# A change to a kernel

A Trainium2 kernel in raw Bass. Each change is traced through the code before it is run; then its result is given, and at the end why.

## The inputs

From the reference program:

~~~python
D_MODEL = 1024
BATCH = 1
SEQ = 512
DEPTH = 2
N_A_LAYERS = DEPTH // 2
N_B_LAYERS = DEPTH - N_A_LAYERS
CONV_KERNEL = 31
HEAD_DIM = 64
N_HEADS = D_MODEL // HEAD_DIM
DILATED_GROUPS = ((128, 1), (512, 4), (2048, 16))
N_DGROUPS = len(DILATED_GROUPS)
GROUP_WIDTH = N_HEADS * HEAD_DIM
BLOCK = 128
ROPE_THETA = 10000.0
N_EXPERT_GROUPS = 4
EXPERTS_PER_GROUP = 4
N_EXPERTS = N_EXPERT_GROUPS * EXPERTS_PER_GROUP
TOP_K_INNER = 2
D_EXPERT = D_MODEL // 2
EPS = 1e-6
kernel_name = "yoco_conformer_dilated_attn_hmoe"
_drawn_inputs = setup_inputs
def setup_inputs(seed: int = 0) -> dict:
    key = jax.random.key(seed)
    ks = jax.random.split(key, 24)
    f32 = jnp.float32
    D = D_MODEL
    def nrm(k, shape, fan_in):
        return jax.random.normal(k, shape, f32) * (fan_in ** -0.5)
    def gain(k, shape):
        return 1.0 + 0.05 * jax.random.normal(k, shape, f32)
    def bias(k, shape):
        return 0.02 * jax.random.normal(k, shape, f32)
    return {
        "x": jax.random.normal(ks[0], (BATCH, SEQ, D), f32),
        "a_norm": gain(ks[1], (N_A_LAYERS, D)),
        "a_w_in": nrm(ks[2], (N_A_LAYERS, D, 2 * D), D),
        "a_b_in": bias(ks[3], (N_A_LAYERS, 2 * D)),
        "a_w_dw": nrm(ks[4], (N_A_LAYERS, CONV_KERNEL, D), CONV_KERNEL),
        "a_b_dw": bias(ks[5], (N_A_LAYERS, D)),
        "a_ln_g": gain(ks[6], (N_A_LAYERS, D)),
        "a_ln_b": bias(ks[7], (N_A_LAYERS, D)),
        "a_w_out": nrm(ks[8], (N_A_LAYERS, D, D), D),
        "a_b_out": bias(ks[9], (N_A_LAYERS, D)),
        "kv_norm": gain(ks[10], (D,)),
        "w_kv": nrm(ks[11], (D, 2 * N_DGROUPS * GROUP_WIDTH), D),
        "b_norm": gain(ks[12], (N_B_LAYERS, D)),
        "b_w_q": nrm(ks[13], (N_B_LAYERS, D, N_DGROUPS * GROUP_WIDTH), D),
        "b_w_o": nrm(ks[14], (N_B_LAYERS, GROUP_WIDTH, D), GROUP_WIDTH),
        "ffn_norm": gain(ks[15], (DEPTH, D)),
        "router_group": nrm(ks[16], (DEPTH, D, N_EXPERT_GROUPS), D),
        "router_expert": nrm(ks[17], (DEPTH, N_EXPERT_GROUPS, D, EXPERTS_PER_GROUP), D),
        "w_gate": nrm(ks[18], (DEPTH, N_EXPERTS, D, D_EXPERT), D),
        "w_up": nrm(ks[19], (DEPTH, N_EXPERTS, D, D_EXPERT), D),
        "w_down": nrm(ks[20], (DEPTH, N_EXPERTS, D_EXPERT, D), D_EXPERT),
        "final_norm": gain(ks[21], (D,)),
    }
def setup_inputs(seed=0):
    import zlib
    import numpy as np
    out = dict(_drawn_inputs(seed))
    spreads = {}
    factors = {'kv_norm': 3.571, 'b_norm': 8.0}
    for name, (base, spread) in spreads.items():
        noise = np.random.default_rng([zlib.crc32(name.encode()), seed]).standard_normal(out[name].shape)
        drawn = base * np.exp(spread * noise) if base else spread * noise
        out[name] = __import__('jax').numpy.asarray(drawn.astype(out[name].dtype))
    for name, factor in factors.items():
        out[name] = (out[name] * factor).astype(out[name].dtype)
    return out
~~~

## The kernel

This version passes the check below. Parts that the changes do not touch are left out, as marked.

~~~python
from contextlib import ExitStack
import concourse.bass as bass
from concourse import mybir
ALU = mybir.AluOpType
ACT = mybir.ActivationFunctionType
AX = mybir.AxisListType.X
F32 = mybir.dt.float32
F32R = mybir.dt.float32r
BF16 = mybir.dt.bfloat16
U16 = mybir.dt.uint16
U32 = mybir.dt.uint32
I32 = mybir.dt.int32
P = 128
D = 1024
T = 512
NT = T // P
KT = D // P
CONV = 31
PAD = CONV - 1
HEAD = 64
NP_HEADS = D // HEAD // 2
NG = 3
E = 16
# ... lines 24 to 28 left out
XB = 8
SLOTS = E + XB
# ... lines 31 to 37 left out
BY_TAPS = (0, 2, 4)
BY_BANDS = (1, 3, 5, 6, 7)
# ... lines 40 to 47 left out
class Steps:
    def __init__(self, eng, sem):
        self.eng, self.sem, self.n, self.base = eng, sem, 0, 0
    def mark(self, ins):
        ins.then_inc(self.sem, 1)
        self.n += 1
    def wait(self, back=0):
        self.eng.wait_ge(self.sem, self.base + self.n - back)
    def step(self, ins):
        self.mark(ins)
        self.wait()
    def enter(self, i, per):
        self.base = i * per + 0
        self.saved, self.per = self.n, per
    def leave(self, trips):
        assert self.n - self.saved == self.per, (self.n - self.saved, self.per)
        self.base = 0
        self.n = self.saved + self.per * trips
class Count:
    def __init__(self, sem, keys, per):
        self.sem = sem
# ... lines 69 to 74 stand in the diff
    y_dram = [nc.dram_tensor(f"y_dram{l}", (2 * T, D), F32).ap() for l in range(2)]
    u_dram = nc.dram_tensor("u_dram", (KT, P, T), F32).ap()
    c_dram = nc.dram_tensor("c_dram", (KT, P, T), F32).ap()
    x_dram = nc.dram_tensor("x_dram", (T, D), F32).ap()
    with ExitStack() as ctx:
        def sb(name, shape, dt=F32):
            return ctx.enter_context(nc.sbuf_tensor(name, shape, dt))
        def sem(name):
            return ctx.enter_context(nc.semaphore(name))
        base = (nc.sbuf_base + 63) // 64 * 64
        def at(name, kib, shape, dt=F32):
            return nc.alloc_sbuf_tensor_at(name, shape, dt, offset=base + int(kib * 1024))
        X = at("X", 0, [P, NT, D])
        HT = at("HT", 16, [P, KT, T])
        HTQ = at("HTQ", 32, [P, KT, T])
        WR = at("WR", 48, [P, 6 * 4096])
        WO = at("WO", 144, [P, KT, D])
        SC = at("SC", 176, [P, 7680])
        ident = at("ident_sb", 206, [P, P])
# ... lines 94 to 97 left out
        idle = at("idle", 207.5625, [P, 1])
# ... lines 99 to 122 left out
        rope_t = at("rope_sb", 192.5, [P, 4, T])
# ... lines 124 to 126 left out
        PS = [ctx.enter_context(nc.psum_tensor(f"PS{b}", [P, 512], F32)) for b in range(8)]
        c16b = c16[:, :].bitcast(BF16)
        ident_b, before_b, ones_b = c16b[:, 0:P], c16b[:, P:2 * P], c16b[:, 2 * P:3 * P]
        HTf = HT[:, :, :].rearrange("p a b -> p (a b)")
        HTQf = HTQ[:, :, :].rearrange("p a b -> p (a b)")
        def cut(buf, at, *dims):
            n = 1
            for d in dims:
                n *= d
            ap = buf[:, at:at + n]
            if len(dims) == 2:
                return ap.rearrange("p (a b) -> p a b", a=dims[0])
            if len(dims) == 3:
                return ap.rearrange("p (a b c) -> p a b c", a=dims[0], b=dims[1])
            if len(dims) == 4:
                return ap.rearrange("p (a b c d) -> p a b c d", a=dims[0], b=dims[1], c=dims[2])
            return ap
# ... lines 144 to 173 left out
        wg = [cut(WR, b * 4096, KT, F) for b in range(2)]
        wu = [cut(WR, (2 + b) * 4096, KT, F) for b in range(2)]
        wd = [cut(WR, (4 + b) * 4096, FT, D) for b in range(2)]
        xg = [cut(SC, b * D, D) for b in range(2)]
        gain_row = cut(SC, 6144, D)
        sil = cut(SC, 4096, F)
        hid = cut(SC, 4608, F)
# ... lines 181 to 187 stand in the diff
            n = 1
            for d in dims:
                n *= d
            ap = cut(HTQf, o, *dims)
            o += n
            return ap.bitcast(dt) if dt != F32 else ap
        fixed = 5632
        def cs(*dims):
# ... lines 196 to 200 left out
            return cut(SC, fixed - n, *dims)
        lg = rs(NT, EG + E)
        RQ = NT * (EG + 1)
# ... lines 204 to 209 stand in the diff
        pick = rs(NT, 1)
        def rs16(n):
            return rs(n // 2).bitcast(BF16)
# ... lines 213 to 219 stand in the diff
        col4 = rs(2 * NT, MAXC)
        col = rs(2 * NT)
        hr = rs(2 * NT, E)
        big = rs16(2 * NT * MAXC * E).rearrange("p (a b c) -> p a b c", a=2 * NT, b=MAXC)
        over = rs(MAXC - 1, E)
        pos = cs(MAXC * E // 2).bitcast(BF16).rearrange("p (a b) -> p a b", a=MAXC)
        nover = rs(1)
        gadd = rs(2 * NT)
# ... lines 228 to 231 left out
        last_i = rs(2, dt=I32)
        two_i = rs(2, dt=I32)
        parity = rs(4)
        slot_ids = rs(SLOTS, dt=U32)
        src_ids = rs(SLOTS, dt=U32)
        rk16 = rs16(2 * NT)
        empty, second, packed_f, dst_f = (rs(SLOTS) for _ in range(4))
# ... lines 239 to 244 stand in the diff
        ties = cs(EG, EG)
        eidx = cs(E)
        assert o <= 4096 and fixed <= 6144
        o = 4096
        def ms(*dims, dt=F32):
            nonlocal o
            n = 1
            for d in dims:
                n *= d
            w = n * mybir.dt.size(dt) // 4
            ap = SC[:, o:o + w]
            o += w
            ap = ap.bitcast(dt) if dt != F32 else ap
            names = "abcd"[:len(dims)]
            return ap if len(dims) == 1 else ap.rearrange(f"p ({' '.join(names)}) -> p {' '.join(names)}", **dict(zip(names, dims)))
# ... lines 260 to 266 stand in the diff
        Kh = [KQ[:, h, :, :] for h in range(2)]
        Qh = [KQ[:, 2 + h, :, :] for h in range(2)]
        Pm = [Pm2[:, h * 1920:(h + 1) * 1920] for h in range(2)]
        masks_b = masks[:, :, :].bitcast(BF16)
        fin_g = cut(WR, 4096, D)
        beats = {(l, stage): [] for l in range(2) for stage in ("rank", "rows")}
        x_in = [sem(f"x_in{n}") for n in range(NT)]
# ... lines 274 to 277 left out
        x_add = Count(sem("x_add"), range(2), [2 * NT] * 2)
        turn_mm = Count(sem("turn_mm"), range(2), [2 * NT] * 2)
        xt_act = Count(sem("xt_act"), range(2), [NT] * 2)
        xt_dve = Count(sem("xt_dve"), range(2), [NT] * 2)
        rt_scaled = Count(sem("rt_scaled"), range(2), [1] * 2)
        rstd_ready = Count(sem("rstd_ready"), range(2), [NT] * 2)
        xn_scaled = Count(sem("xn_scaled"), range(2), [NT] * 2)
        sq_done = Count(sem("sq_done"), norms, [NT] * 5)
        eps_set = sem("eps_set")
        std_ready = Count(sem("std_ready"), norms, [NT] * 5)
        xn_ready = Count(sem("xn_ready"), norms, [NT, NT - 1, NT, NT - 1, 0])
        xT_ready = Count(sem("xT_ready"), norms, [KT, 0, KT, 0, 0])
        ht_act = Count(sem("ht_act"), norms, [KT, 0, 2 * KT, 0, 0])
        ht_dve = Count(sem("ht_dve"), norms, [KT, 0, 2 * KT, 0, 0])
        x_upd = Count(sem("x_upd"), norms, [0, 0, NT, 0, NT])
        v_steps, p_steps = sem("v_steps"), sem("p_steps")
        win_in = [sem(f"win_in{b}") for b in range(2)]
        u_mm, sig_done, glu_done, conv_mm, yph_done = (sem(s) for s in ("u_mm", "sig_done", "glu_done", "conv_mm", "yph_done"))
        lead_done = Count(sem("lead_done"), ("w_in", "w_out"), [KT, KT])
        wil_done, taps_done = sem("wil_done"), sem("taps_done")
# ... lines 298 to 300 left out
        bout_added, mean_mm, ln_d, ln_sq, var_mm = (sem(s) for s in ("bout_added", "mean_mm", "ln_d", "ln_sq", "var_mm"))
        ln_n, silu_done, wout_mm = (sem(s) for s in ("ln_n", "silu_done", "wout_mm"))
        silu_lead, silu_trail = sem("silu_lead"), sem("silu_trail")
        conv_init = sem("conv_init")
# ... lines 305 to 311 stand in the diff
        gexp_done = Count(sem("gexp_done"), L2, [2] * 2)
        both_ready = Count(sem("both_ready"), L2, [1] * 2)
        rank_mm = Count(sem("rank_mm"), L2, [1] * 2)
        routed = Count(sem("routed"), L2, [1] * 2)
        hot_ready = Count(sem("hot_ready"), L2, [1] * 2)
        slots_mm = Count(sem("slots_mm"), L2, [1] * 2)
        scol_done = [sem(f"scol_done{l}") for l in L2]
        dcol_done = [sem(f"dcol_done{l}") for l in L2]
        gathered = [[sem(f"gathered{l}{b}") for b in range(2)] for l in L2]
        xgT_mm = [[sem(f"xgT_mm{l}{b}") for b in range(2)] for l in L2]
        row_in = Count(sem("row_in"), L2, [16] * 2)
        wg_in = [[sem(f"wg_in{l}{b}") for b in range(2)] for l in L2]
        wu_in = [[sem(f"wu_in{l}{b}") for b in range(2)] for l in L2]
        wd_in = [[sem(f"wd_in{l}{b}") for b in range(2)] for l in L2]
        gate_mm = [sem(f"gate_mm{l}") for l in L2]
        up_mm = [sem(f"up_mm{l}") for l in L2]
        hT_mm = [sem(f"hT_mm{l}") for l in L2]
        down_mm = [sem(f"down_mm{l}") for l in L2]
        sil_done = [sem(f"sil_done{l}") for l in L2]
        hid_done = [sem(f"hid_done{l}") for l in L2]
        hidT_done = [sem(f"hidT_done{l}") for l in L2]
        y_done = [sem(f"y_done{l}") for l in L2]
        gh_done, gl_done, uh_done, ul_done, xh_done, xl_done, y_free = (
            [sem(f"{name}{l}") for l in L2] for name in ("gh_done", "gl_done", "uh_done", "ul_done", "xh_done", "xl_done", "y_free"))
        y_stored = [[sem(f"y_stored{l}{b}") for b in range(2)] for l in L2]
        att_const, masks_in = sem("att_const"), sem("masks_in")
# ... lines 338 to 340 left out
        rope_ab_done, hi_done, oTh_done, oTl_done, x_spilled = (sem(s) for s in ("rope_ab_done", "hi_done", "oTh_done", "oTl_done", "x_spilled"))
        rope_done, v_done = (sem(s) for s in ("rope_done", "v_done"))
# ... lines 343 to 348 stand in the diff
            return ap.rearrange("p (s t) -> p s t", s=PH)
        block = ctx.enter_context(nc.Block())
        @block.sync
        def _(sp):
            for n in range(NT):
                sp.dma_start(X[:, n, :], x[0, n * P:(n + 1) * P, :]).then_inc(x_in[n], 16)
# ... lines 355 to 362 left out
            sp.wait_ge(u_mm, KT)
            sp.wait_ge(taps_done, len(BY_TAPS))
            sp.dma_start(WO[:, 0:KT // 2, :], a["w_out"][:, 0:KT // 2, :]).then_inc(wout_in[0], 16)
            sp.wait_ge(conv_in[0], (len(BY_BANDS) + 1) // 2 * PH * 16)
# ... lines 367 to 371 left out
            sp.dma_start(gain_row, a["ffn_norm"][0].to_broadcast([P, D])).then_inc(row_in.sem, 16)
            def moe_sp(l):
# ... lines 374 to 393 left out
                if l == 1:
                    expert_load(1, E + 1, 1, wd, "w_down", wd_in)
# ... lines 396 to 402 stand in the diff
                        j = sp.value_load(blk_e[0:1, bass.ds(2 * i + b, 1)], min_val=0, max_val=E - 1) + l * E
                        for dst, name, s, used in ((wg, "w_gate", wg_in, gate_mm), (wu, "w_up", wu_in, up_mm), (wd, "w_down", wd_in, down_mm)):
                            sp.wait_ge(used[l], uses + b)
                            expert_load(l, j, b, dst, name, s)
                with sp.Fori(1, last) as i:
                    expert_loads(i, (0, 1), 2 * i - 1)
                expert_loads(last, (0,), 2 * before + 1)
                with sp.If(two > 0):
                    expert_loads(last, (1,), 2 * before + 1)
# ... lines 412 to 422 stand in the diff
            for m in range(NU):
                unit(a["w_qkv"][m], m)
            sp.dma_start(rope_t[:, :, :], a["rope"]).then_inc(att_const, 16)
            for n in range(NT):
                sp.wait_ge(x_upd.sem, x_upd.at("kv", n + 1))
                sp.dma_start(x_dram[n * P:(n + 1) * P, :], X[:, n, :]).then_inc(x_spilled, 16)
            sp.wait_ge(xT_ready.sem, xT_ready.at("kv", KT))
            sp.dma_start(masks[:, :, :].rearrange("p a b -> p (a b)"), a["masks"]).then_inc(masks_in, 16)
            with sp.Fori(0, NP_HEADS - 1) as i:
                for u in range(9):
                    sp.wait_ge(wl_done, 9 * i + (u + 1))
                    unit(a["w_qkv"][bass.ds(9 * i + (u + NU), 1), :, :].rearrange("e p n -> (e p) n"), u % NU)
            def last_units(ms):
                for m in ms:
# ... lines 437 to 443 left out
            for n in range(NT - 1):
                sp.dma_start(X[:, n, :], x_dram[n * P:(n + 1) * P, :]).then_inc(x_in[n], 16)
            last_units(range(9 * NP_HEADS + NU, 9 * NP_HEADS + KT))
            sp.wait_ge(unit_mm, 9 * NP_HEADS + 1)
            sp.dma_start(X[:, NT - 1, :], x_dram[(NT - 1) * P:, :]).then_inc(x_in[NT - 1], 16)
            sp.wait_ge(oT_done, 2 * NP_HEADS)
            sp.dma_start(rt.rearrange("p a b -> p (a b)"), a["router"][1]).then_inc(rt_in.sem, 16)
            sp.dma_start(gain_row, a["ffn_norm"][1].to_broadcast([P, D])).then_inc(row_in.sem, 16)
# ... lines 452 to 457 left out
        def _(pool):
# ... lines 459 to 462 left out
            nc.gpsimd.memset(onesf, 1.0 / D).then_inc(conv_init, 1)
# ... lines 464 to 469 left out
            for n in range(NT):
                nc.gpsimd.tensor_tensor(X[:, n, :], X[:, n, :], b_out_sb, ALU.add).then_inc(bout_added, 1)
            def moe_pool(l):
# ... lines 473 to 476 left out
                nc.gpsimd.iota(seq_i, pattern=[[1, P]], base=0, channel_multiplier=0).then_inc(iota_done.sem, 1)
                nc.gpsimd.iota(part_i, pattern=[[0, 2 * NT]], base=0, channel_multiplier=1).then_inc(iota_done.sem, 1)
# ... lines 479 to 481 left out
                    pool.wait_ge(xn_scaled.sem, xn_scaled.at(l, n + 1))
                    nc.gpsimd.tensor_tensor(rows, rows, gain_row, ALU.mult).then_inc(xn_ready.sem, 1)
# ... lines 484 to 490 stand in the diff
                        pool.wait_ge(xgT_mm[l][b], n)
                        pool.wait_ge(scol_done[l], 2 * n + (b - 1))
                    if b > 0 or not isinstance(n, int) or n > 0:
                        nc.gpsimd.tensor_tensor(idle[:, :], ident[:, 0:1], ident[:, 0:1], ALU.mult)
                    pool.indirect_dma_start(xg[b], None, xn_dram[l], bass.IndirectOffsetOnAxis(ap=scol[b], axis=0),
                                            bounds_check=T - 1, oob_is_err=False).then_inc(gathered[l][b], 16)
                def scatter(b, n):
                    nc.gpsimd.tensor_copy(dcol[b], slot_ids[:, bass.ds(2 * n + b, 1)]).then_inc(dcol_done[l], 1)
                    pool.wait_ge(y_done[l], 2 * n + (b + 2))
                    pool.wait_ge(dcol_done[l], 2 * n + (b + 1))
                    nc.gpsimd.tensor_tensor(idle[:, :], ident[:, 0:1], ident[:, 0:1], ALU.mult)
                    pool.indirect_dma_start(y_dram[l], bass.IndirectOffsetOnAxis(ap=dcol[b], axis=0), yst[b], None,
                                            bounds_check=2 * T - 1, oob_is_err=False).then_inc(y_stored[l][b], 16)
                pool.wait_ge(src_ready.sem, src_ready.at(l, 1))
                for b in range(2):
# ... lines 506 to 513 stand in the diff
                    nc.gpsimd.tensor_tensor(spare[:, 7:8], ident[:, 0:1], ident[:, 0:1], ALU.mult).then_inc(y_free[l], 1)
                def pair(i, more):
                    if not isinstance(i, int):
                        stored(i)
                    for b in range(2):
                        if more:
                            pool.wait_ge(gathered[l][b], (i + 2) * 16)
                            gather(b, i + 2)
                        scatter(b, i)
# ... lines 523 to 536 stand in the diff
            steps.step(nc.gpsimd.memset(KQ[HEAD:P, :, :, :], 0.0))
            for h in range(2):
                steps.step(nc.gpsimd.memset(Kh[h][HEAD:HEAD + 1, :, :], 1.0))
            pool.wait_ge(x_spilled, NT * 16)
            steps.step(nc.gpsimd.memset(QKh[HEAD:P, :, :, :].bitcast(F32), 0.0))
            nc.gpsimd.memset(idle[:, :], 0.0).then_inc(att_init, 1)
            def turning_sums(i):
                for t in range(6):
# ... lines 545 to 548 left out
                    for h in range(2):
                        rows = slice(h * HEAD, (h + 1) * HEAD)
                        to, cos, sin = dst[h][0:HEAD, g, :], rope_ab[rows, 2 * (t % 2), :], rope_ab[rows, 2 * (t % 2) + 1, :]
                        if g > 0:
                            to = to.rearrange("p (n t) -> p t n", n=NT)
                            cos, sin = (ap.rearrange("p (t n) -> p t n", n=NT) for ap in (cos, sin))
                        nc.gpsimd.tensor_tensor(to, cos, sin, ALU.add).then_inc(rope_done, 1)
# ... lines 556 to 560 left out
        def _(act):
            act.dma_start(ident[:, :], a["ident"]).then_inc(const_in, 16)
# ... lines 563 to 565 left out
            act.dma_start(b_out_sb, a["b_out"].to_broadcast([P, D])).then_inc(bout_in, 16)
            act.dma_start(rt.rearrange("p a b -> p (a b)"), a["router"][0]).then_inc(rt_in.sem, 16)
            def norm_act(k):
                def square(n):
                    if k == "a":
                        act.wait_ge(x_in[n], 16)
                    else:
                        act.wait_ge(x_upd.sem, x_upd.at(k, n + 1))
                    nc.scalar.activation(XN[k][:, n, :], X[:, n, :], ACT.Square, accum_out=ss[:, n:n + 1]).then_inc(sq_done.sem, 1)
# ... lines 575 to 687 left out
            def rows_norm_act(l):
# ... lines 689 to 698 left out
                def scale(n):
                    act.wait_ge(rstd_ready.sem, rstd_ready.at(l, n + 1))
                    nc.scalar.activation(XN[k][:, n, :], X[:, n, :], ACT.Copy, scale=rstd[:, n:n + 1]).then_inc(xn_scaled.sem, 1)
# ... lines 702 to 711 left out
            def moe_act(l):
# ... lines 713 to 716 left out
                def lead(src, dst, w_in, done, n):
                    act.wait_ge(w_in, n * 16)
                    for q in range(2):
                        kts = slice(q * KT // 2, (q + 1) * KT // 2)
                        nc.scalar.activation(dst[:, kts, :], src[:, kts, :], ACT.Copy).then_inc(done, 1)
# ... lines 722 to 725 left out
                def up_lead(b, n, used):
                    if used is not None:
                        act.wait_ge(up_mm[l], used)
                    lead(wu[b], wuh, wu_in[l][b], uh_done[l], n)
                def rows_lead(b, n):
                    act.wait_ge(xgT_mm[l][b], n)
                    for q in range(2):
                        nc.scalar.activation(xgh[b][:, 4 * q:4 * q + 4, :], PS[ROW_BANKS[b][q]][:, :].rearrange("p (a b) -> p a b", a=4),
                                             ACT.Copy).then_inc(xh_done[l], 1)
# ... lines 735 to 739 left out
                two = act.value_load(two_i[0:1, 0:1], min_val=0, max_val=1)
                last = act.value_load(last_i[0:1, 0:1], min_val=E // 2 - 1, max_val=(E + XB) // 2 - 1)
                def pair(i, more):
                    def silu_gate(b):
                        act.wait_ge(gate_mm[l], 2 * i + (b + 1))
# ... lines 745 to 754 stand in the diff
                        up_lead(1, i + 1, 2 * i + 1)
                        silu_gate(1)
# ... lines 757 to 762 left out
                    else:
                        with act.If(two > 0):
# ... lines 765 to 772 stand in the diff
                pair(last, False)
            moe_act(0)
            def leading(s, n, m, used):
# ... lines 776 to 778 left out
                nc.scalar.activation(wh[:, s, :], wraw[:, s, :], ACT.Copy).then_inc(wh_done, 1)
            norm_act("kv")
            def pair_act(i):
                def copy_leading(h):
# ... lines 783 to 790 left out
                    if h == 0:
# ... lines 792 to 794 left out
                        nc.scalar.activation(QKh[0:HEAD, 1, 2, :], Kh[h][0:HEAD, 2, :], ACT.Copy).then_inc(hi_done, 1)
                    else:
                        nc.scalar.activation(QKh[0:HEAD, 1, :, :], Kh[h][0:HEAD, :, :], ACT.Copy).then_inc(hi_done, 1)
                for u in range(9):
                    g = u - 6
                    if g >= 0:
# ... lines 801 to 803 left out
                        nc.scalar.activation(vT[:, :], PS[2 + g % 2][:, :], ACT.Copy).then_inc(vT_done, 1)
# ... lines 805 to 809 left out
                    if g >= 0:
                        act.wait_ge(v_mm, 3 * i + (g + 1))
                        nc.scalar.activation(Vs[:, g, :, :, 0:HEAD], PS[2 + g % 2][:, :].rearrange("p (n h d) -> p n h d", n=NT, h=2),
                                             ACT.Copy).then_inc(v_done, 1)
                if isinstance(i, int):
                    act.wait_ge(oT_done, 2)
                    nc.scalar.activation(oT0h[:, :], oT[:, 0, :], ACT.Copy).then_inc(oTh_done, 1)
# ... lines 817 to 837 left out
        def _(dve):
# ... lines 839 to 844 left out
            def norm_dve(k, update=None):
                if update:
                    update(0)
                for n in range(NT):
                    if update and n + 1 < NT:
                        update(n + 1)
                    one = slice(n, n + 1)
                    dve.wait_ge(std_ready.sem, std_ready.at(k, n + 1))
                    steps.step(V.reciprocal(rstd[:, one], rstd[:, one]))
                    if k == "out":
                        if n == 0:
                            dve.wait_ge(fin_in, 16)
                        V.scalar_tensor_tensor(XN[k][:, n, :], X[:, n, :], rstd[:, one], fin_g, ALU.mult, ALU.mult).then_inc(y_ready, 1)
                    else:
                        V.tensor_scalar(XN[k][:, n, :], X[:, n, :], rstd[:, one], None, ALU.mult).then_inc(xn_ready.sem, 1)
                if k == "out":
                    return
                if k == "kv":
                    trailing(0, 1)
                    for n, (q, kt) in enumerate(KV_ORDER):
                        if n in (6, 10):
                            trailing(n // 4, n // 4 + 1)
                        dst, hi, v = (HQl, HQh, V_NORM["q"]) if q else (HTl, HTh, V_NORM["kv"])
                        dve.wait_ge(ht_act.sem, ht_act.at(k, n + 1))
                        V.scalar_tensor_tensor(dst[:, kt, :], PS[kt][:, :], vn[:, v + kt:v + kt + 1], hi[:, kt, :].bitcast(F32),
                                               ALU.mult, ALU.subtract).then_inc(ht_dve.sem, 1)
                elif k == "a":
                    for kt in range(KT):
                        if kt == 2:
                            trailing_in(0)
                        dve.wait_ge(ht_act.sem, ht_act.at(k, kt + 1))
                        V.scalar_tensor_tensor(turned(HTal[:, kt, :]), in_phases(PS[kt][:, :]), vn[:, V_NORM[k] + kt:V_NORM[k] + kt + 1],
                                               turned(HTh[:, kt, :].bitcast(F32)), ALU.mult, ALU.subtract).then_inc(ht_dve.sem, 1)
# ... lines 878 to 966 left out
            for c in range(KT):
                V.tensor_tensor(HTQ[:, c, :], HTQ[:, c, :], PS[4][:, :], ALU.subtract).then_inc(ln_d, 1)
# ... lines 969 to 973 left out
            dve.wait_ge(var_mm, KT)
            V.tensor_scalar(lnstd, PS[5][:, :], EPS, None, ALU.add).then_inc(ln_d, 1)
            dve.wait_ge(ln_sq, KT + 1)
            steps.step(V.reciprocal(lnstd, lnstd))
            dve.wait_ge(ln_d, KT)
            for c in range(KT + 2):
                if c < KT:
                    V.tensor_tensor(HTQ[:, c, :], HTQ[:, c, :], lnstd, ALU.mult).then_inc(ln_n, 1)
# ... lines 982 to 986 left out
            def rows_norm_dve(l, mm):
                def add(n, h):
                    dve.wait_ge(mm, 2 * n + h + 1)
                    V.tensor_tensor(X[:, n, h * 512:(h + 1) * 512], X[:, n, h * 512:(h + 1) * 512], PS[2 * n + h][:, :], ALU.add).then_inc(x_add.sem, 1)
# ... lines 991 to 1004 left out
                add(NT - 1, 0)
                copy_turned(NT - 2)
                add(NT - 1, 1)
                copy_turned(NT - 1)
                invert(NT - 1)
                dve.wait_ge(row_in.sem, row_in.at(l, 16))
# ... lines 1011 to 1020 stand in the diff
            def routing_tables(l):
                dve.wait_ge(rt_in.sem, rt_in.at(l, 16))
                gain = vn[:, V_NORM[f"f{l}"]:V_NORM[f"f{l}"] + KT]
                V.tensor_tensor(rt, rt, gain.rearrange("p (a o) -> p a o", o=1).to_broadcast([P, KT, EG + E]), ALU.mult).then_inc(rt_scaled.sem, 1)
                steps.step(V.memset(ties, 0.0))
# ... lines 1026 to 1037 left out
                dve.wait_ge(iota_done.sem, iota_done.at(l, 2))
# ... lines 1039 to 1042 left out
            def routing(l):
# ... lines 1044 to 1063 left out
                steps.wait()
# ... lines 1065 to 1085 left out
                steps.wait()
# ... lines 1087 to 1102 left out
                steps.wait(2)
                steps.step(V.tensor_tensor(packed_f, packed_f, low, ALU.add))
                steps.step(V.tensor_tensor(dst_f, packed_f, empty, ALU.add))
                V.tensor_tensor(scol2, dst_f[:, 0:2], second[:, 0:2], ALU.add).then_inc(src_ready.sem, 1)
# ... lines 1107 to 1120 left out
                steps.mark(V.tensor_copy(blk_e[:, E:E + XB], blk_f))
                beat(l, "rows")
                for q in range(4):
                    steps.mark(V.tensor_scalar(half4[:, q:q + 1], nover, float(2 * q), None, ALU.is_gt))
                    steps.mark(V.tensor_scalar(parity[:, q:q + 1], nover, float(2 * q), None, ALU.is_equal))
                steps.wait()
                beat(l, "rows")
# ... lines 1128 to 1137 stand in the diff
                steps.step(V.tensor_scalar(gden, pick, 1.0, None, ALU.add))
                steps.step(V.tensor_tensor(gsum, gsum, gden, ALU.mult))
                steps.step(V.reciprocal(wt[0], gsum))
                steps.step(V.tensor_tensor(wt[1], wt[0], pick, ALU.mult))
            def moe_dve(l):
# ... lines 1143 to 1152 left out
                def rows_trail(b, m):
                    for q in range(2):
                        dve.wait_ge(xh_done[l], 2 * m + (q + 1))
                        ins = V.tensor_tensor(xgl[b][:, 4 * q:4 * q + 4, :], PS[ROW_BANKS[b][q]][:, :].rearrange("p (a b) -> p a b", a=4),
# ... lines 1157 to 1161 left out
                two = dve.value_load(two_i[0:1, 0:1], min_val=0, max_val=1)
                last = dve.value_load(last_i[0:1, 0:1], min_val=E // 2 - 1, max_val=(E + XB) // 2 - 1)
# ... lines 1164 to 1169 stand in the diff
                        dve.wait_ge(up_mm[l], 2 * i + (b + 1))
                        V.tensor_tensor(hid, PS[1][:, :], sil, ALU.mult).then_inc(hid_done[l], 1)
# ... lines 1172 to 1176 left out
                    if more:
# ... lines 1178 to 1184 left out
                        copy_hidT(1)
                        up_trail(0, 2 * i + 2)
# ... lines 1187 to 1212 stand in the diff
                for t in range(6):
                    tab = 2 if t < 3 else 0
# ... lines 1215 to 1221 left out
                    for q in range(4):
                        s, d = 32 * (q ^ 1), 32 * q
                        ins = V.tensor_tensor(rope_ab[d:d + 32, 2 * (t % 2) + 1, :], src[s:s + 32, :], rope_t[s:s + 32, tab + 1, :], ALU.mult)
# ... lines 1225 to 1227 left out
                def maxima(h):
# ... lines 1229 to 1236 left out
                    steps.wait()
                    V.tensor_tensor(NM[:, 4:8], NM[:, 4:8], NM[:, 8:12], ALU.min).then_inc(max_done, 1)
                def maxima_row(h):
# ... lines 1240 to 1243 left out
                    V.tensor_tensor(Qh[h][HEAD:HEAD + 1, 1:, :].rearrange("p g (n t) -> p g n t", n=NT),
                                    PS[1][0:1, :].rearrange(one, o=1, n=NT).to_broadcast([1, NG - 1, NT, P]),
                                    rowt[0:1, :].rearrange(one, o=1, n=NT).to_broadcast([1, NG - 1, NT, P]), ALU.min).then_inc(row_done, 1)
# ... lines 1247 to 1255 left out
                for h in range(2):
# ... lines 1257 to 1260 left out
                    V.tensor_tensor(oT[h * HEAD:(h + 1) * HEAD, bass.ds(i, 1), :].rearrange("p a b -> p (a b)"), O[0:HEAD, :], inv, ALU.mult).then_inc(oT_done, 1)
# ... lines 1262 to 1275 left out
                V.tensor_tensor(WBl[:, c - half, :], wraw[:, m % NU, :], WBh[:, c - half, :].bitcast(F32), ALU.subtract).then_inc(wl_done, 1)
            routing_tables(1)
# ... lines 1278 to 1285 stand in the diff
            def norm_pe(k):
                for n in range(NT):
                    pe.wait_ge(xn_ready.sem, xn_ready.at(k, n + 1))
                    for kt in range(KT):
                        ins = M.transpose(PS[kt][:, n * P:(n + 1) * P], XN[k][:, n, kt::KT], ident[:, :])
                        if n == NT - 1:
                            ins.then_inc(xT_ready.sem, 1)
            def project_out(l, mm, tile_ready, row_used, rows, weights):
                def products(c, n, h):
                    hi, lo = rows(c, slice(n * P, (n + 1) * P))
# ... lines 1296 to 1431 left out
            def moe_pe(l):
# ... lines 1433 to 1446 left out
                two = pe.value_load(two_i[0:1, 0:1], min_val=0, max_val=1)
                last = pe.value_load(last_i[0:1, 0:1], min_val=E // 2 - 1, max_val=(E + XB) // 2 - 1)
# ... lines 1449 to 1463 left out
                def pair(i, more):
# ... lines 1465 to 1477 left out
                    def up(b):
                        if b == 0:
                            pe.wait_ge(xl_done[l], 2 * i + 2)
                        project(PS[1][:, :], b, 2 * i + b, wuh, wul[b], ul_done[l]).then_inc(up_mm[l], 1)
# ... lines 1482 to 1486 left out
                    def down(b):
                        pe.wait_ge(wd_in[l][b], (i + 1) * 16)
                        pe.wait_ge(hidT_done[l], 2 * i + (b + 1))
                        pe.wait_ge(y_done[l], 2 * i + (b + 1))
# ... lines 1491 to 1505 left out
                        down(1)
                    else:
# ... lines 1508 to 1519 stand in the diff
            moe_pe(0)
            norm_pe("kv")
            def prepared(q, kt):
                pe.wait_ge(ht_dve.sem, ht_dve.at("kv", KV_ORDER.index((q, kt)) + 1))
            def pair_pe(i):
# ... lines 1525 to 1528 left out
                for t in range(6):
                    hi, lo, g = (HQh, HQl, t) if t < 3 else (HTh, HTl, t - 3)
                    if t == 3:
                        pe.wait_ge(ht_act.sem, ht_act.at("kv", 2 * KT))
                        pe.wait_ge(ht_dve.sem, ht_dve.at("kv", 2 * KT))
# ... lines 1534 to 1666 left out
def constants():
    import numpy as np
    i, j = np.arange(P)[:, None], np.arange(P)[None, :]
    ident = np.eye(P, dtype=np.float32)
# ... lines 1671 to 1683 left out
    rope = np.stack([cos, sin * sign, cos * scale, sin * sign * scale], 1)
    return {"ident": ident, "c16": c16, "masks": masks, "rope": np.ascontiguousarray(rope, np.float32)}
def lay_out(i):
# ... lines 1687 to 1710 left out
    kv = f["w_kv"].reshape(P, KT, 2, NG, NP_HEADS, P)
# ... lines 1712 to 1731 left out
~~~

## The check

Each version is built for the chip and then run in the instruction-level simulator with its race detector on. The run must end, and the outputs must be finite and agree with the reference within bounds. A version can fail by a data race, a semaphore race, a deadlock, NaN or inf, wrong values, a read of memory that it has not written, or a refusal by the build. The simulator fills memory that was never written with NaN and refuses most reads of bytes that still belong to an earlier tile. The race detector takes semaphore waits and drains, with what follows from them, as order. Queue order serves between TensorE's matmuls and transposes, except in the row-tile case below; on another engine it does not order a compute instruction's write after an earlier compute instruction's read, whatever the distance. It also counts as data races, when nothing orders them, two engines on one PSUM bank and 32-partition quadrant, reads included; two matmuls from different row tiles of one tiling mode into one bank and quadrant; and two Pool instructions in which different Q7 cores both read or both write the same 16 partitions, the cores being counted from each operand's start partition. A wait on an engine's compute instruction covers its earlier compute instructions. Most reads of SBUF or PSUM bytes last written under another tensor's name are refused, padding included.

## Change 1, to the kernel above

~~~diff
--- before.py
+++ after.py
@@ -69,6 +69,11 @@
         self.before = {k: sum(per[:i]) for i, k in enumerate(keys)}
     def at(self, key, n):
         return self.before[key] + n
+class Later:
+    def __init__(self, sem, base):
+        self.sem, self.base = sem, base
+    def at(self, n):
+        return self.base + n
 def build_program(nc, a):
     x, out = a["x"], a["out"]
     xn_dram = [nc.dram_tensor(f"xn_dram{l}", (T, D), F32).ap() for l in range(2)]
@@ -181,7 +186,9 @@
         hidT = cut(SC, 5120, FT, P)
         yst = [cut(SC, 5632 + b * D, D) for b in range(2)]
         rt = cut(SC, 7680 - KT * (EG + E), KT, EG + E)
-        yg = [cut(HTf, 0, NT, D), cut(SC, 0, NT, D)]
+        yq = [[cut(SC, (2 * s + k) * D, D) for k in range(2)] for s in range(2)]
+        zeros = cut(SC, 2 * D, D)
+        SUM_BANKS = (5, 7, 0, 1)
         o = 0
         def rs(*dims, dt=F32):
             nonlocal o
@@ -204,6 +211,7 @@
         gmax, gsum, gden = rs(NT, 1), rs(NT, 1), rs(NT, 1)
         gexp = rs(NT, EG)
         gsel = rs(NT, EG)
+        part = cut(HTQf, o, NT, P)
         diff, above = rs(RQ, EG, EG), rs(RQ, EG, EG)
         place = rs(RQ, EG)
         tops_in, tops = rs(2 * NT, E), rs(2 * NT)
@@ -213,7 +221,8 @@
         hot_all = rs16(2 * NT * E).rearrange("p (a b) -> p a b", a=2 * NT)
         hot = [hot_all[:, k * NT:(k + 1) * NT, :].rearrange("p n (g e) -> p n g e", g=EG) for k in range(2)]
         both = rs16(NT * E).rearrange("p (a b) -> p a b", a=NT)
-        wt = [rs(NT, 1) for _ in range(2)]
+        wt_all = rs(2 * NT)
+        wt = [wt_all[:, k * NT:(k + 1) * NT].rearrange("p (n o) -> p n o", o=1) for k in range(2)]
         rk = rs(2 * NT)
         ge = rs(2 * NT, MAXC + 1)
         inblk = rs(2 * NT, MAXC)
@@ -239,6 +248,11 @@
         scol2 = rs(2, dt=U32)
         scol = [scol2[:, b:b + 1] for b in range(2)]
         dcol = [rs(1, dt=U32) for _ in range(2)]
+        zcol = [rs(1, dt=U32) for _ in range(2)]
+        rk_hot = rs16(2 * NT * P).rearrange("p (a b) -> p a b", a=2 * NT)
+        last2 = rs(2)
+        mix = [rs(2 * NT) for _ in range(2)]
+        spread_w = [rs(T) for _ in range(2)]
         ones48 = cs(MAXC - 1, E)
         limits = cs(MAXC + 1)
         xcols = cs(XB)
@@ -260,7 +274,6 @@
         seq_i, seq = ms(P, dt=I32), ms(P, dt=BF16)
         part_i = ms(2 * NT, dt=I32)
         what = ms(2 * NT, 2, dt=BF16)
-        rk_hot = ms(2 * NT, P, dt=BF16)
         col_hot = ms(2 * NT, SLOTS, dt=BF16)
         col_what = ms(2 * NT, 2, SLOTS, dt=BF16)
         assert o <= 5632
@@ -305,7 +318,7 @@
         L2 = range(2)
         xn_stored = Count(sem("xn_stored"), L2, [NT * 16] * 2)
         rt_in = Count(sem("rt_in"), L2, [16] * 2)
-        iota_done = Count(sem("iota_done"), L2, [4] * 2)
+        iota_done = Count(sem("iota_done"), L2, [5] * 2)
         src_ready = Count(sem("src_ready"), L2, [1] * 2)
         logit_mm = Count(sem("logit_mm"), L2, [1] * 2)
         gdiff = Count(sem("gdiff"), L2, [1] * 2)
@@ -343,6 +356,11 @@
         s1_mm, max_done, row_mm, vT_done, v_mm = (sem(s) for s in ("s1_mm", "max_done", "row_mm", "vT_done", "v_mm"))
         s2_mm, exp_done, pv_mm, oT_done, wo_mm = (sem(s) for s in ("s2_mm", "exp_done", "pv_mm", "oT_done", "wo_mm"))
         fin_in, y_ready, out_stored = sem("fin_in"), sem("y_ready"), sem("out_stored")
+        sum_mm = [Later(u_mm, KT), Later(conv_mm, len(BY_BANDS))]
+        sum_add = [Later(glu_done, KT), Later(ln_d, KT + 1)]
+        spread_set = Later(ln_n, KT)
+        spread_mm, spread_sb = Later(var_mm, KT), Later(sig_done, KT)
+        y_added, y_cleared = Later(taps_done, len(BY_TAPS)), Later(sem("y_cleared"), 0)
         def in_phases(ap):
             return ap.rearrange("p (t s) -> p s t", s=PH)
         def turned(ap):
@@ -396,7 +414,6 @@
                 sp.wait_ge(routed.sem, routed.at(l, 1))
                 last = sp.value_load(last_i[0:1, 0:1], min_val=E // 2 - 1, max_val=(E + XB) // 2 - 1)
                 two = sp.value_load(two_i[0:1, 0:1], min_val=0, max_val=1)
-                seconds = sp.value_load(two_i[0:1, 1:2], min_val=E // 2 * 16, max_val=(E + XB) // 2 * 16)
                 before = sp.value_load(last_i[0:1, 1:2], min_val=E // 2 - 2, max_val=(E + XB) // 2 - 2)
                 def expert_loads(i, bs, uses):
                     for b in bs:
@@ -412,11 +429,14 @@
                 if l == 1:
                     sp.wait_ge(gate_mm[1], 2 * last + two + 1)
                     sp.dma_start(fin_g, a["final_norm"].to_broadcast([P, D])).then_inc(fin_in, 16)
-                sp.wait_ge(y_stored[l][0], (last + 1) * 16)
-                sp.wait_ge(y_stored[l][1], seconds)
+                for b in range(2):
+                    sp.wait_ge(y_stored[l][b], last * 16)
+                sp.wait_ge(y_cleared.sem, y_cleared.at(32 * (l + 1)))
                 for n in range(NT):
+                    if n >= 2:
+                        sp.wait_ge(y_added.sem, y_added.at(l * NT + n - 1))
                     for k in range(2):
-                        sp.dma_start(yg[k][:, n, :], y_dram[l][k * T + n * P:k * T + (n + 1) * P, :]).then_inc(x_in[n], 16)
+                        sp.dma_start(yq[n % 2][k], y_dram[l][k * T + n * P:k * T + (n + 1) * P, :]).then_inc(x_in[n], 16)
             moe_sp(0)
             def unit(src, s):
                 sp.dma_start(wraw[:, s, :], src).then_inc(wu_raw[s], 16)
@@ -484,7 +504,8 @@
                 pool.wait_ge(xn_stored.sem, xn_stored.at(l, NT * 16))
                 for b in range(2):
                     nc.gpsimd.memset(xg[b], 0.0).then_inc(iota_done.sem, 1)
-                pool.wait_ge(iota_done.sem, iota_done.at(l, 4))
+                nc.gpsimd.memset(zeros, 0.0).then_inc(iota_done.sem, 1)
+                pool.wait_ge(iota_done.sem, iota_done.at(l, 5))
                 def gather(b, n):
                     if not isinstance(n, int) or n > 0:
                         nc.gpsimd.tensor_copy(scol[b], src_ids[:, bass.ds(2 * n + b, 1)]).then_inc(scol_done[l], 1)
@@ -506,8 +527,14 @@
                     gather(b, 0)
                 pool.wait_ge(routed.sem, routed.at(l, 1))
                 last = pool.value_load(last_i[0:1, 0:1], min_val=E // 2 - 1, max_val=(E + XB) // 2 - 1)
-                two = pool.value_load(two_i[0:1, 0:1], min_val=0, max_val=1)
                 before = pool.value_load(last_i[0:1, 1:2], min_val=E // 2 - 2, max_val=(E + XB) // 2 - 2)
+                def clear(b):
+                    nc.gpsimd.tensor_copy(zcol[b], slot_ids[:, bass.ds(2 * last + b, 1)]).then_inc(p_steps, 1)
+                    steps.n += 1
+                    steps.wait()
+                    nc.gpsimd.tensor_tensor(idle[:, :], ident[:, 0:1], ident[:, 0:1], ALU.mult)
+                    pool.indirect_dma_start(y_dram[l], bass.IndirectOffsetOnAxis(ap=zcol[b], axis=0), zeros, None,
+                                            bounds_check=2 * T - 1, oob_is_err=False).then_inc(y_cleared.sem, 16)
                 def stored(n):
                     for b in range(2):
                         pool.wait_ge(y_stored[l][b], n * 16)
@@ -523,14 +550,13 @@
                 for b in range(2):
                     pool.wait_ge(gathered[l][b], 16)
                     gather(b, 1)
+                for b in range(2):
+                    clear(b)
                 pair(0, True)
                 with pool.Fori(1, before) as i:
                     pair(i, True)
                 pair(before, False)
                 stored(last)
-                scatter(0, last)
-                with pool.If(two > 0):
-                    scatter(1, last)
             moe_pool(0)
             pool.wait_ge(xn_ready.sem, xn_ready.at("kv", NT))
             steps.step(nc.gpsimd.memset(Vs[:, :, :, :, :], 1.0))
@@ -745,10 +771,11 @@
                         act.wait_ge(hid_done[l], 2 * i + (b + 1))
                         nc.scalar.activation(sil, PS[0][:, :], ACT.Silu).then_inc(sil_done[l], 1)
                     def store_y(b):
+                        to = yst[b] if more else yst[0]
                         act.wait_ge(down_mm[l], 2 * i + (b + 1))
                         act.wait_ge(y_free[l], i + 1)
-                        nc.scalar.activation(yst[b][:, 0:512], PS[3][:, :], ACT.Copy)
-                        nc.scalar.activation(yst[b][:, 512:1024], PS[4][:, :], ACT.Copy).then_inc(y_done[l], 1)
+                        nc.scalar.activation(to[:, 0:512], PS[3][:, :], ACT.Copy)
+                        nc.scalar.activation(to[:, 512:1024], PS[4][:, :], ACT.Copy).then_inc(y_done[l], 1)
                     silu_gate(0)
                     if more:
                         gate_lead(1, i + 1, 2 * i + 1)
@@ -765,8 +792,12 @@
                             gate_lead(1, i + 1, 2 * i + 1)
                             up_lead(1, i + 1, 2 * i + 1)
                             silu_gate(1)
+                        act.wait_ge(spread_mm.sem, spread_mm.at(l + 1))
+                        nc.scalar.activation(spread_w[0], PS[5][:, :], ACT.Copy).then_inc(spread_sb.sem, 1)
                         store_y(0)
                         with act.If(two > 0):
+                            act.wait_ge(sum_mm[l].sem, sum_mm[l].at(2 * NT))
+                            nc.scalar.activation(spread_w[0], PS[6][:, :], ACT.Copy)
                             store_y(1)
                 with act.Fori(0, last) as i:
                     pair(i, True)
@@ -1011,10 +1042,20 @@
                 dve.wait_ge(rstd_ready.sem, rstd_ready.at(l, NT))
                 V.scalar_tensor_tensor(XN[f"f{l}"][:, NT - 1, :], X[:, NT - 1, :], rstd[:, NT - 1:NT], gain_row,
                                        ALU.mult, ALU.mult).then_inc(xn_scaled.sem, 1)
-            def combined(n, l):
+            def add_stored(n, l):
                 dve.wait_ge(x_in[n], 48 * (l + 1))
-                steps.step(V.scalar_tensor_tensor(X[:, n, :], yg[0][:, n, :], wt[0][:, n, :], X[:, n, :], ALU.mult, ALU.add))
-                V.scalar_tensor_tensor(X[:, n, :], yg[1][:, n, :], wt[1][:, n, :], X[:, n, :], ALU.mult, ALU.add).then_inc(x_upd.sem, 1)
+                steps.step(V.scalar_tensor_tensor(X[:, n, :], yq[n % 2][0], wt[0][:, n, :], X[:, n, :], ALU.mult, ALU.add))
+                V.scalar_tensor_tensor(X[:, n, :], yq[n % 2][1], wt[1][:, n, :], X[:, n, :], ALU.mult, ALU.add).then_inc(y_added.sem, 1)
+            def add_sum(n, h):
+                cols = slice(h * 512, (h + 1) * 512)
+                return V.tensor_tensor(X[:, n, cols], X[:, n, cols], PS[SUM_BANKS[(2 * n + h) % 4]][:, :], ALU.add)
+            def add_last(n, l, two):
+                if n == 0:
+                    dve.wait_ge(sum_add[l].sem, 2 * NT * two + sum_add[l].at(0))
+                for h in range(2):
+                    dve.wait_ge(sum_mm[l].sem, 2 * NT * two + sum_mm[l].at(2 * n + h + 1))
+                    ins = add_sum(n, h)
+                ins.then_inc(x_upd.sem, 1)
                 dve.wait_ge(x_upd.sem, x_upd.at(("kv", "out")[l], n + 1))
             def bc(ap, *shape):
                 return ap.to_broadcast(list(shape))
@@ -1128,10 +1169,10 @@
                 steps.mark(V.tensor_reduce(gadd[:, 0:1], parity, AX, ALU.add))
                 steps.step(V.tensor_reduce(nover, half4, AX, ALU.add))
                 steps.mark(V.tensor_copy(two_i[:, 0:1], gadd[:, 0:1]))
-                steps.step(V.tensor_tensor(gadd[:, 1:2], gadd[:, 0:1], nover, ALU.add))
-                steps.mark(V.tensor_scalar(two_i[:, 1:2], gadd[:, 1:2], float(E // 2 - 1), 16.0, ALU.add, ALU.mult))
                 steps.mark(V.tensor_scalar(last_i[:, 1:2], nover, float(E // 2 - 2), None, ALU.add))
                 V.tensor_scalar(last_i[:, 0:1], nover, float(E // 2 - 1), None, ALU.add).then_inc(routed.sem, 1)
+                for b in range(2):
+                    steps.mark(V.tensor_scalar(last2[:, b:b + 1], nover, 2.0, float(E - 2 + b), ALU.mult, ALU.add))
             def mixing_weights(l):
                 dve.wait_ge(gexp_done.sem, gexp_done.at(l, 2))
                 steps.mark(V.tensor_reduce(gsum, gexp, AX, ALU.add))
@@ -1164,6 +1205,17 @@
                 gate_trail(0, 0, [1])
                 rows_trail(1, 1)
                 up_trail(0, 0)
+                def place_last(b):
+                    def over_rows(ap):
+                        return ap.rearrange("p (n o) -> p n o", o=1).to_broadcast([P, NT, P])
+                    to = spread_w[b].rearrange("p (n r) -> p n r", n=NT)
+                    steps.step(V.scalar_tensor_tensor(mix[b], col, last2[:, b:b + 1], wt_all, ALU.is_equal, ALU.mult))
+                    steps.mark(V.tensor_tensor(to, rk_hot[:, 0:NT, :], over_rows(mix[b][:, 0:NT]), ALU.mult))
+                    steps.step(V.tensor_tensor(part, rk_hot[:, NT:, :], over_rows(mix[b][:, NT:]), ALU.mult))
+                    if b == 0:
+                        steps.step(V.tensor_tensor(to, to, part, ALU.add))
+                    else:
+                        V.tensor_tensor(to, to, part, ALU.add).then_inc(spread_set.sem, 1)
                 def pair(i, more):
                     def hidden(b):
                         dve.wait_ge(sil_done[l], 2 * i + (b + 1))
@@ -1187,26 +1239,37 @@
                         rows_trail(1, 2 * i + 3)
                         dve.wait_ge(down_mm[l], 2 * i + 2)
                     else:
+                        steps.wait()
+                        for b in range(2):
+                            place_last(b)
                         with dve.If(two > 0):
                             gate_trail(1, 2 * i + 1)
                         hidden(0)
                         with dve.If(two > 0):
                             up_trail(1, 2 * i + 1)
                         copy_hidT(0)
+                        for n in range(NT):
+                            add_stored(n, l)
+                        dve.wait_ge(y_added.sem, y_added.at((l + 1) * NT))
                         with dve.If(two > 0):
                             hidden(1)
                             copy_hidT(1)
+                            for n in range(NT):
+                                for h in range(2):
+                                    dve.wait_ge(sum_mm[l].sem, sum_mm[l].at(2 * n + h + 1))
+                                    add_sum(n, h).then_inc(sum_add[l].sem, 1)
                 with dve.Fori(0, last) as i:
                     pair(i, True)
                 pair(last, False)
+                return two
             dve.wait_ge(bout_added, NT)
             routing_tables(0)
             rows_norm_dve(0, wout_mm)
-            moe_dve(0)
+            two_0 = moe_dve(0)
             def trailing(s, m):
                 dve.wait_ge(wh_done, m)
                 V.tensor_tensor(wl[:, s, :], wraw[:, s, :], wh[:, s, :].bitcast(F32), ALU.subtract).then_inc(wl_done, 1)
-            norm_dve("kv", lambda n: combined(n, 0))
+            norm_dve("kv", lambda n: add_last(n, 0, two_0))
             dve.wait_ge(att_const, 16)
             per = 2 * 5 + 2 * 1 + 2 * 1
             def pair_dve(i):
@@ -1278,8 +1341,8 @@
             for n in range(NT):
                 dve.wait_ge(x_in[n], 64)
             rows_norm_dve(1, wo_mm)
-            moe_dve(1)
-            norm_dve("out", lambda n: combined(n, 1))
+            two_1 = moe_dve(1)
+            norm_dve("out", lambda n: add_last(n, 1, two_1))
         @block.tensor
         def _(pe):
             M = nc.tensor
@@ -1508,12 +1571,34 @@
                         with pe.If(two > 0):
                             gate(1)
                         transpose_hidden(0)
+                        pe.wait_ge(spread_set.sem, spread_set.at(l + 1))
+                        for b in range(2):
+                            for n in range(NT):
+                                ins = M.transpose(PS[5 + b][:, n * P:(n + 1) * P], spread_w[b][:, n * P:(n + 1) * P], ident[:, :])
+                        ins.then_inc(spread_mm.sem, 1)
                         with pe.If(two > 0):
                             up(1)
                         down(0)
+                        def sum_rows(n, h):
+                            return M.matmul(PS[SUM_BANKS[(2 * n + h) % 4]][:, :], spread_w[0][:, n * P:(n + 1) * P],
+                                            yst[0][:, h * 512:(h + 1) * 512], start=True, stop=True).then_inc(sum_mm[l].sem, 1)
+                        pe.wait_ge(spread_sb.sem, spread_sb.at(l + 1))
                         with pe.If(two > 0):
                             transpose_hidden(1)
+                            pe.wait_ge(y_done[l], 2 * i + 2)
+                            for n in range(NT):
+                                for h in range(2):
+                                    if n >= 2:
+                                        pe.wait_ge(sum_add[l].sem, sum_add[l].at(2 * (n - 2) + h + 1))
+                                    sum_rows(n, h)
                             down(1)
+                        pe.wait_ge(y_done[l], 2 * i + two + 2)
+                        pe.wait_ge(sum_add[l].sem, 2 * NT * two + sum_add[l].at(0))
+                        for n in range(NT):
+                            if n >= 2:
+                                pe.wait_ge(x_upd.sem, x_upd.at(("kv", "out")[l], n - 1))
+                            for h in range(2):
+                                sum_rows(n, h)
                 with pe.Fori(0, last) as i:
                     pair(i, True)
                 pair(last, False)
~~~

### Trace

1. Hunks in order.
   - `Later` holds a fixed base over an existing semaphore.
   - `yg` (HT and SC) becomes `yq` in SC words 0..4096. `zeros` is SC 2048..3072, and `SUM_BANKS` is 5, 7, 0, 1.
   - `part` aliases HTQ scratch at `diff` and `above`. `wt_all` joins the two weight tables.
   - `zcol`, `rk_hot` (moved out of SC), `last2`, `mix` and `spread_w` are added to the HTQ scratch.
   - `iota_done` goes from 4 to 5.
   - New counters go over u_mm, conv_mm, glu_done, ln_d, ln_n, var_mm, sig_done and taps_done, plus a new `y_cleared`.
   - SP: the wait for all stored rows becomes `last * 16` on each buffer, plus `y_cleared` and `y_added`.
   - Pool: zero memset, `clear(b)`, and the last pair's scatters removed.
   - ACT: the last pair stores into `yst[0]` only, and copies PS5 and PS6 to `spread_w[0]`.
   - DVE: `add_stored`, `add_sum`, `add_last`, `last2`, `place_last`; the `seconds` computation is removed.
   - PE: spread transposes into PS5 and PS6, then `sum_rows` into four banks.

2. HTQ space. Growth is 2 + 512 + 2 + 16 + 1024 = 1556 words. The older total has left-out lines, so the 4096-word assertion cannot be added up. The visible old pieces (640 for `diff` and `above`, 256 for `big` if MAXC is 4, 128 each for `hr` and `tops_in`, the rest small) come to about 1800. No overflow shows. `part` needs 512 words and lies over the 640 words of `diff` and `above`, which are routing comparison scratch.

3. Last slot numbers. After the reduce, `nover` is the half count h, and `last_i[:,0:1]` is h + 7. `last2` is 2h + 14 + b, that is 2 * last + b. With h = 0 this gives 14 and 15. The removed `steps.step` on gadd ordered nothing that the remaining three writes need: all read `nover` or `gadd[:,0:1]`, completed by the preceding step. `routed` on the last of them covers the earlier ones. `last2` is read after the `steps.wait()` in the last pair. Closed.

4. Can `yq[0]` (SC 0..2048) overwrite a live `xg`? SP waits `y_stored[l][b] >= last * 16` for both b. For b = 1 that needs the scatter of pair last-1, hence `y_done` 2(last-1)+3, hence `down(1)` of that pair. In that pair PE's branch ends with `down(1)`, and DVE's branch does `rows_trail(1, 2 * i + 3)` before waiting for `down_mm`. The transposes that read xg appear to lie before `down(1)`, though the PE lines are left out. `yq[1]` covers `zeros`, and SP waits `y_cleared.at(32 * (l + 1))`: two clears of 16 per layer. Closed as far as printed.

5. Buffer reuse. For n = 2 SP waits `y_added.at(l*NT + 1)`, for n = 3 `l*NT + 2`. These release `yq[0]` and `yq[1]` from rows 0 and 1. Each x_in[n] gets 32 per layer on top of its earlier 16 (48 in layer 0). Closed.

6. Last pair with two = 1. ACT writes `yst[0]` after `y_free` reaches last+1, which `stored(last)` supplies. PE waits `y_done` 2*last+2, issues 8 sums, and ACT waits `sum_mm` +8 before copying PS6 to `spread_w[0]` and rewriting `yst[0]`. PE then waits `y_done` 2*last+3, which also covers the ACT copy before it. With two = 0 the final wait is 2*last+2. Bank reuse in the first set waits `sum_add`: n = 2, h = 0 waits +1 and reuses PS5. The second set waits for all 8 additions. Closed, no cycle visible.

7. DVE `add_stored` comes before `hidden(1)`. Its DMA data depends on pairs up to last-1 and on the clears, for rows 2 and 3 also on `y_added` of its own earlier additions, and in layer 1 also on the last pair's `gate_mm`; none of these waits for the sums. Is there a cycle through `sum_add`? PE's first four sums need no addition, and DVE reaches its additions after `copy_hidT(1)`, fed by `transpose_hidden(1)` issued before the sums. No deadlock.

8. What did the removed SP waits protect? The old code waited `y_stored[l][0] >= (last + 1) * 16` and `seconds`, so every expert's output had left `yst` before SP went on. The new loop's strongest wait on later work is `y_added >= 2` in layer 0. SP then continues directly with `unit(a["w_qkv"][m], m)` for m below NU and `sp.dma_start(rope_t[:, :, :], a["rope"])`. The printed text and the hunk are contiguous here: old lines 412 to 422 end at the body of `unit`, and the next printed line is `for m in range(NU):`. No wait stands in between.

9. Addresses of that rope load. `SC = at("SC", 176, [P, 7680])` spans 176 to 206 KiB. `rope_t = at("rope_sb", 192.5, [P, 4, T])` is 4 * 512 * 4 = 8192 bytes, from 192.5 to 200.5 KiB. The offset in SC is 16.5 KiB = word 4224, to word 6272. In that range lie:
   - most of `sil` (4096..4608);
   - `hid` (4608..5120);
   - `hidT` (5120..5632);
   - the first 640 words of `yst[0]` (5632..6656).

10. Are these live when SP may issue the load? `y_added` 2 is raised by DVE's `add_stored(1, 0)`, after `copy_hidT(0)` of the last pair. PE's `down(0)` reads `hidT` after that copy; nothing makes `y_added` wait for it. ACT's `store_y(0)` writes `yst[0]` only after `down_mm`, and PE's `sum_rows` reads `yst[0]` later still. With two = 1, `hidden(1)` and `copy_hidT(1)` also write hid and hidT after all of `add_stored`. Is any order present the other way, making the load wait? Its SP predecessors are the x_in loads (not waited on) and unit loads without waits. The Trainium skill's DMA page says that order comes from completion semaphores, with any wait taken on the issuing sequencer before dispatch; SP has none for `down_mm`, `sum_mm` or `x_upd` here. The `x_upd` waits stand after the rope load, only before the x_dram spill.

11. So the rope DMA write and PE's reads of `yst[0]` in `sum_rows`, ACT's writes of `yst[0]` and PE's read of `hidT` are unordered. This holds for either value of `two`, in layer 0. The unit loads into `wraw` lost the same protection against last-pair weight reads; where `wraw` lies is in left-out lines, so that one stays open.

12. Other places. The transposes into PS5 and PS6 follow `spread_set`, after DVE's row reads. ACT's PS5 copy precedes the sums through `spread_sb`. The layer 1 `fin_g` load keeps its own gate wait. No earlier certain failure appears.

13. Weighing. The rope load over `hidT` and `yst[0]` is an unordered access on every schedule, and a detector working from semaphore order should report it whatever the timing. Depending on arrival it could also corrupt sums or leave bytes under another name, but those are consequences of the same missing order. The forecast is a data race in SBUF at the end of the first expert layer.

Verdict before the run: it fails with a data race (chance of passing: 5 in 100).

### Result

The version failed with a data race.

~~~text
RaceCondition: Single-core race (core 0)
WRITE(rope_sb_97) without proper synchronization with prior op READ(SC_54) which is PE instruction #2089, but this WRITE is only synchronized with PE instructions through #2076. The current op is SDMA packets on HWDGE queue of SP (qSPDynamicHW) engines 0,1,2,3,4,5,6,7,8,9,10,11,12,13,14,15 (#81 on engine 0).
Prior Instruction I-5198 :  PE Matmult out=[dt.float32@PS4_set:[[512, 128], [1, 512]]] in=[dt.float32@WR_52_set+16896:[[24576, 128], [1, 512]], dt.float32@SC_54_set+5120:[[7680, 128], [1, 128]]] start_tensor_calc=True stop_tensor_calc=False tile_size=(128, 128) tile_position=(0, 0) 
Current Instruction I-324 :  SP DMACopy out=[dt.float32@rope_sb_97_set:[[2048, 128], [1, 2048]]] in=[dt.float32@rope_set:[[2048, 128], [1, 2048]]] queue=qSPDynamicHW mode=Copy oob_is_err=True cce_op=AluOpType.bypass single_packet=False ant_dge_precooked=True  update:S[att_const]+=16
~~~

## Trying a fix

Steps 10 and 11 found it: SP's rope load (I-324) lacks order after PE #2089, I-5198, down's read of hidT at SC+5120. SP must wait for all sums. Likewise norm_pe("kv") overwrites PS5, PS7, PS0, PS1 before add_last(2) and add_last(3) read them.

~~~diff
--- before.py
+++ after.py
@@ -438,4 +438,5 @@
                     for k in range(2):
                         sp.dma_start(yq[n % 2][k], y_dram[l][k * T + n * P:k * T + (n + 1) * P, :]).then_inc(x_in[n], 16)
+                sp.wait_ge(sum_mm[l].sem, 2 * NT * two + sum_mm[l].at(2 * NT))
             moe_sp(0)
             def unit(src, s):
@@ -1604,4 +1605,5 @@
                 pair(last, False)
             moe_pe(0)
+            pe.wait_ge(x_upd.sem, x_upd.at("kv", NT))
             norm_pe("kv")
             def prepared(q, kt):
~~~

The last sum follows every down and both fills of yst[0], so the unit and rope loads become ordered. Its PE waits need only x_upd 1 and 2, which DVE raises before waiting for the norm, so no cycle shows. The x_upd wait keeps the four sum banks until all additions end. Both counts are totals already used elsewhere. Main risk: XN, wraw or another left-out alias over scratch that the sums still read. Chance of passing: 77 in 100.

The patched version passed the check.

The run confirms that both waits together build, end and match the reference; neither was tried alone, and the patched version was not run on a chip. The patch cures the fault. The unit loads and layer 1's SP now also wait for all sums, and the kv transposes for all additions. That the PE wait is needed rests on the printed lines; the runs do not show it. In the forecast, "need only x_upd 1 and 2" is false: the sums also wait on `y_done` and `sum_add`.

## Why change 1 failed

By the check, this DMA write, which no wait orders after PE's earlier read, is a race. Before change 1, SP's waits `(last + 1) * 16` and `seconds` followed the scatters, so `y_done` and `down_mm`. A chip could be harmed: the DMA can overwrite `hidT` before it is read; the Trainium skill's DMA page has the issuing engine wait. Two engines unordered on one PSUM bank and quadrant race too.

The trace in hindsight. The forecast of a data race was right. Steps 8 to 10 decided it: the lowered waits, words 4224 to 6272 over `hidT`, and `y_added` not covering `down(0)`. The 1556 words, the 640 words of `yst[0]`, the `y_done` values and the two 16-step clears hold.

Step 4 leaned on left-out PE lines, step 2 guessed MAXC and the old total, and step 11 left `wraw` open. The build going through settles the space doubt. The message does not settle `wraw`; the patched version makes those loads wait for all sums as well, so its pass does not show whether they needed it. Step 12 did not look at `norm_pe("kv")` writing the `SUM_BANKS` that `add_last` still reads.

To carry over. When a change weakens a wait at the end of a phase, list each later DMA or instruction that relied on it and check that the bytes it writes, aliases included, are still ordered after their last readers and writers. When it adds PSUM readers there, check the next phase's writers to those banks too.
